# Recurrence phase start-up: the x and B/C loads split into chunk 0 and the rest, and the first chunk's gated-delta decay tables shared between Pool and Vector

A Trainium2 kernel in raw Bass, reviewed for correctness before it was run.

## The reference

~~~python
import math
import jax, jax.numpy as jnp
from jax import lax
import numpy as np
D_MODEL = 1024
BATCH = 1
SEQ = 1024
DEPTH = 1
DEC_BATCH = 8
DEC_SEQ = 8
PAST_LEN = 8192
PAGE_SIZE = 128
N_META = 16
H_A = 4
DK_A = 128
DV_A = 128
D_QK_A = H_A * DK_A
D_A = H_A * DV_A
D_QKV_A = 2 * D_QK_A + D_A
CONV_A = 4
H_B = 8
P_B = 64
D_B = H_B * P_B
G_B = 2
N_B = 128
D_XBC = D_B + 2 * G_B * N_B
CONV_B = 4
D_C = 512
CONV_C = 3
D_MIX = D_A + D_B + D_C
CHUNK = 64
PROJ_SPLITS = (D_QKV_A, D_A, H_A, H_A, D_XBC, D_B, H_B, D_C, D_C, D_C)
D_PROJ = D_QKV_A + D_A + 2 * H_A + D_XBC + D_B + H_B + 3 * D_C
N_EGROUPS = 4
EXP_PER_GROUP = 4
N_EXPERTS = N_EGROUPS * EXP_PER_GROUP
TOP_K = 2
D_FF_E = 256
EPS = 1e-6
kernel_name = "hymba_gdn_ssd_shortconv_hmoe_step"
def rmsnorm(x, w):
    xf = x.astype(jnp.float32)
    y = xf * lax.rsqrt(jnp.mean(xf * xf, axis=-1, keepdims=True) + EPS)
    return (y * w.astype(jnp.float32)).astype(x.dtype)
def l2norm(x):
    return x * lax.rsqrt(jnp.sum(x * x, axis=-1, keepdims=True) + EPS)
def causal_conv(u, hist, w):
    width, L = w.shape[0], u.shape[1]
    up = jnp.concatenate([hist.astype(u.dtype), u], axis=1)
    y = up[:, 0:L] * w[0]
    for i in range(1, width):
        y = y + up[:, i:i + L] * w[i]
    return y, up[:, L:]
def chunk_len(L):
    return CHUNK if L % CHUNK == 0 else L
def to_chunks(t, c):
    b, L, h = t.shape[:3]
    return t.reshape(b, L // c, c, h, *t.shape[3:]).swapaxes(2, 3)
def from_chunks(t):
    b, n, h, c = t.shape[:4]
    return t.swapaxes(2, 3).reshape(b, n * c, h, *t.shape[4:])
def decay_matrix(G):
    c = G.shape[-1]
    mask = jnp.tril(jnp.ones((c, c), bool))
    return jnp.exp(jnp.where(mask, G[..., :, None] - G[..., None, :], -jnp.inf))
def gdn_chunked(q, k, v, beta, g, S0):
    c = chunk_len(q.shape[1])
    q, k, v, beta, g = (to_chunks(t, c) for t in (q, k, v, beta, g))
    G = jnp.cumsum(g, axis=-1)
    dec = decay_matrix(G)
    strict = jnp.tril(jnp.ones((c, c), q.dtype), -1)
    kb = k * beta[..., None]
    A = jnp.eye(c, dtype=q.dtype) + jnp.einsum('bnhid,bnhjd->bnhij', kb, k) * dec * strict
    rhs = jnp.concatenate([v * beta[..., None], kb * jnp.exp(G)[..., None]], axis=-1)
    sol = lax.linalg.triangular_solve(A, rhs, left_side=True, lower=True, unit_diagonal=True)
    dv = v.shape[-1]
    U, Wk = sol[..., :dv], sol[..., dv:]
    qk = jnp.einsum('bnhid,bnhjd->bnhij', q, k) * dec
    qg = q * jnp.exp(G)[..., None]
    g_last = G[..., -1]
    kd = k * jnp.exp(g_last[..., None] - G)[..., None]
    def step(S, xs):
        u, wk, qg_c, qk_c, kd_c, gl = xs
        w = u - jnp.einsum('bhck,bhkv->bhcv', wk, S)
        o = jnp.einsum('bhck,bhkv->bhcv', qg_c, S) + jnp.einsum('bhij,bhjv->bhiv', qk_c, w)
        S = jnp.exp(gl)[..., None, None] * S + jnp.einsum('bhck,bhcv->bhkv', kd_c, w)
        return S, o
    xs = tuple(jnp.moveaxis(t, 1, 0) for t in (U, Wk, qg, qk, kd, g_last))
    S, o = lax.scan(step, S0, xs)
    return from_chunks(jnp.moveaxis(o, 0, 1)), S
def ssd_chunked(xdt, g, Bh, Ch, h0):
    c = chunk_len(xdt.shape[1])
    xdt, g, Bh, Ch = (to_chunks(t, c) for t in (xdt, g, Bh, Ch))
    G = jnp.cumsum(g, axis=-1)
    dec = decay_matrix(G)
    cb = jnp.einsum('bnhis,bnhjs->bnhij', Ch, Bh) * dec
    y_diag = jnp.einsum('bnhij,bnhjp->bnhip', cb, xdt)
    g_last = G[..., -1]
    dS = jnp.einsum('bnhjs,bnhjp->bnhps', Bh * jnp.exp(g_last[..., None] - G)[..., None], xdt)
    def step(h, xs):
        ds, gl = xs
        return jnp.exp(gl)[..., None, None] * h + ds, h
    hT, h_starts = lax.scan(step, h0, (jnp.moveaxis(dS, 1, 0), jnp.moveaxis(g_last, 1, 0)))
    h_starts = jnp.moveaxis(h_starts, 0, 1)
    y = y_diag + jnp.einsum('bnhis,bnhps->bnhip', Ch * jnp.exp(G)[..., None], h_starts)
    return from_chunks(y), hT
def run_segments(core, seq_args, state, seg_lens):
    outs, start = [], 0
    for L in seg_lens:
        o, state = core(*(a[:, start:start + L] for a in seq_args), state)
        outs.append(o)
        start += L
    return jnp.concatenate(outs, axis=1), state
def token_mixers(hn, hist_a, hist_b, hist_c, s_a, s_b, seg_lens, w_in, conv_a_w, a_log_a,
                 dt_bias_a, onorm_a_w, conv_b_w, conv_b_b, a_log_b, dt_bias_b, d_skip_b,
                 onorm_b_w, conv_c_w, w_out):
    f32 = jnp.float32
    bsz, L, _ = hn.shape
    proj = jnp.einsum('bld,dp->blp', hn, w_in)
    qkv_a, z_a, b_a, a_a, xbc_b, z_b, dt_b, h_c, c_c, b_c = jnp.split(
        proj, np.cumsum(PROJ_SPLITS)[:-1].tolist(), axis=-1)
    qkv, new_hist_a = causal_conv(qkv_a, hist_a, conv_a_w)
    qkv = jax.nn.silu(qkv).astype(f32)
    q, k, v = jnp.split(qkv, [D_QK_A, 2 * D_QK_A], axis=-1)
    q = l2norm(q.reshape(bsz, L, H_A, DK_A)) * (DK_A ** -0.5)
    k = l2norm(k.reshape(bsz, L, H_A, DK_A))
    v = v.reshape(bsz, L, H_A, DV_A)
    beta = jax.nn.sigmoid(b_a.astype(f32))
    g_a = -jnp.exp(a_log_a.astype(f32)) * jax.nn.softplus(a_a.astype(f32) + dt_bias_a.astype(f32))
    o_a, s_a = run_segments(gdn_chunked, (q, k, v, beta, g_a), s_a.astype(f32), seg_lens)
    o_a = rmsnorm(o_a, onorm_a_w) * jax.nn.silu(z_a.astype(f32).reshape(bsz, L, H_A, DV_A))
    o_a = o_a.reshape(bsz, L, D_A).astype(hn.dtype)
    xbc, new_hist_b = causal_conv(xbc_b, hist_b, conv_b_w)
    xbc = jax.nn.silu(xbc + conv_b_b).astype(f32)
    xs, Bm, Cm = jnp.split(xbc, [D_B, D_B + G_B * N_B], axis=-1)
    xs = xs.reshape(bsz, L, H_B, P_B)
    Bh = jnp.repeat(Bm.reshape(bsz, L, G_B, N_B), H_B // G_B, axis=2)
    Ch = jnp.repeat(Cm.reshape(bsz, L, G_B, N_B), H_B // G_B, axis=2)
    dt = jax.nn.softplus(dt_b.astype(f32) + dt_bias_b.astype(f32))
    g_b = -jnp.exp(a_log_b.astype(f32)) * dt
    y_b, s_b = run_segments(ssd_chunked, (xs * dt[..., None], g_b, Bh, Ch), s_b.astype(f32), seg_lens)
    y_b = (y_b + d_skip_b.astype(f32)[:, None] * xs).reshape(bsz, L, D_B) * jax.nn.silu(z_b.astype(f32))
    y_b = rmsnorm(y_b.reshape(bsz, L, G_B, D_B // G_B), onorm_b_w.reshape(G_B, D_B // G_B))
    y_b = y_b.reshape(bsz, L, D_B).astype(hn.dtype)
    y_c, new_hist_c = causal_conv(c_c * h_c, hist_c, conv_c_w)
    y_c = b_c * y_c
    mixed = jnp.concatenate([o_a, y_b, y_c], axis=-1)
    out = jnp.einsum('blm,md->bld', mixed, w_out)
    return out, new_hist_a, new_hist_b, new_hist_c, s_a, s_b
def hier_moe(h, w_router_g, w_router_e, w_gate, w_up, w_down):
    f32 = jnp.float32
    p_grp = jax.nn.softmax(jnp.einsum('bld,dg->blg', h, w_router_g).astype(f32), axis=-1)
    g_idx = jnp.argmax(p_grp, axis=-1)
    g_hot = jax.nn.one_hot(g_idx, N_EGROUPS, dtype=f32)
    p_top = jnp.sum(p_grp * g_hot, axis=-1)
    le = jnp.einsum('bld,de->ble', h, w_router_e).astype(f32)
    le = le.reshape(*le.shape[:2], N_EGROUPS, EXP_PER_GROUP)
    le_sel = jnp.einsum('blge,blg->ble', le, g_hot)
    top_v, top_i = lax.top_k(jax.nn.softmax(le_sel, axis=-1), TOP_K)
    top_v = top_v / jnp.sum(top_v, axis=-1, keepdims=True)
    e_idx = g_idx[..., None] * EXP_PER_GROUP + top_i
    comb = jnp.einsum('blke,blk->ble', jax.nn.one_hot(e_idx, N_EXPERTS, dtype=f32),
                      top_v * p_top[..., None])
    hg = jnp.einsum('bld,edf->blef', h, w_gate)
    hu = jnp.einsum('bld,edf->blef', h, w_up)
    act = jax.nn.silu(hg) * hu * comb.astype(h.dtype)[..., None]
    return jnp.einsum('blef,efd->bld', act, w_down)
def trunk_layer(x, hist_a, hist_b, hist_c, s_a, s_b, seg_lens, mix_w, moe_w, norm1_w, norm2_w):
    m, hist_a, hist_b, hist_c, s_a, s_b = token_mixers(
        rmsnorm(x, norm1_w), hist_a, hist_b, hist_c, s_a, s_b, seg_lens, *mix_w)
    x = x + m
    x = x + hier_moe(rmsnorm(x, norm2_w), *moe_w)
    return x, (s_a.astype(x.dtype), hist_a, s_b.astype(x.dtype), hist_b, hist_c)
def stack_layers(states, i):
    return jnp.stack([s[i] for s in states], axis=0)
def setup_inputs(seed: int = 0) -> dict:
    key = jax.random.key(seed)
    ks = iter(jax.random.split(key, 40))
    f32 = jnp.float32
    def nrm(shape, scale):
        return jax.random.normal(next(ks), shape, f32) * scale
    def gain(shape):
        return 1.0 + nrm(shape, 0.02)
    def a_log(shape):
        return jnp.log(jax.random.uniform(next(ks), shape, f32, 1.0, 16.0))
    def dt_bias(shape):
        dt = jnp.exp(jax.random.uniform(next(ks), shape, f32, math.log(1e-3), math.log(1e-1)))
        return dt + jnp.log(-jnp.expm1(-dt))
    return {
        'x_prompt': nrm((BATCH, SEQ, D_MODEL), 1.0),
        'x_sample': nrm((DEC_BATCH, DEC_SEQ, D_MODEL), 1.0),
        'state_gdn': nrm((DEPTH, DEC_BATCH, H_A, DK_A, DV_A), 0.5),
        'state_gdn_conv': nrm((DEPTH, DEC_BATCH, CONV_A - 1, D_QKV_A), 1.0),
        'state_ssd': nrm((DEPTH, DEC_BATCH, H_B, P_B, N_B), 0.5),
        'state_ssd_conv': nrm((DEPTH, DEC_BATCH, CONV_B - 1, D_XBC), 1.0),
        'state_sconv': nrm((DEPTH, DEC_BATCH, CONV_C - 1, D_C), 1.0),
        'meta_tokens': nrm((N_META, D_MODEL), 1.0),
        'norm1_w': gain((DEPTH, D_MODEL)),
        'w_in': nrm((DEPTH, D_MODEL, D_PROJ), D_MODEL ** -0.5),
        'conv_a_w': nrm((DEPTH, CONV_A, D_QKV_A), CONV_A ** -0.5),
        'a_log_a': a_log((DEPTH, H_A)),
        'dt_bias_a': dt_bias((DEPTH, H_A)),
        'onorm_a_w': gain((DEPTH, DV_A)),
        'conv_b_w': nrm((DEPTH, CONV_B, D_XBC), CONV_B ** -0.5),
        'conv_b_b': nrm((DEPTH, D_XBC), 0.02),
        'a_log_b': a_log((DEPTH, H_B)),
        'dt_bias_b': dt_bias((DEPTH, H_B)),
        'd_skip_b': gain((DEPTH, H_B)),
        'onorm_b_w': gain((DEPTH, D_B)),
        'conv_c_w': nrm((DEPTH, CONV_C, D_C), CONV_C ** -0.5),
        'w_out': nrm((DEPTH, D_MIX, D_MODEL), D_MIX ** -0.5),
        'norm2_w': gain((DEPTH, D_MODEL)),
        'w_router_g': nrm((DEPTH, D_MODEL, N_EGROUPS), D_MODEL ** -0.5),
        'w_router_e': nrm((DEPTH, D_MODEL, N_EXPERTS), D_MODEL ** -0.5),
        'w_gate': nrm((DEPTH, N_EXPERTS, D_MODEL, D_FF_E), D_MODEL ** -0.5),
        'w_up': nrm((DEPTH, N_EXPERTS, D_MODEL, D_FF_E), D_MODEL ** -0.5),
        'w_down': nrm((DEPTH, N_EXPERTS, D_FF_E, D_MODEL), D_FF_E ** -0.5),
        'final_norm_w': gain((D_MODEL,)),
    }
def reference(x_prompt, x_sample, state_gdn, state_gdn_conv, state_ssd, state_ssd_conv, state_sconv,
              meta_tokens, norm1_w, w_in, conv_a_w, a_log_a, dt_bias_a, onorm_a_w, conv_b_w, conv_b_b,
              a_log_b, dt_bias_b, d_skip_b, onorm_b_w, conv_c_w, w_out, norm2_w, w_router_g,
              w_router_e, w_gate, w_up, w_down, final_norm_w):
    bp = x_prompt.shape[0]
    dtp = x_prompt.dtype
    meta = jnp.broadcast_to(meta_tokens.astype(dtp)[None], (bp, N_META, x_prompt.shape[2]))
    x_p = jnp.concatenate([meta, x_prompt], axis=1)
    x_s = x_sample
    seg_p = (N_META, x_prompt.shape[1])
    seg_s = (x_sample.shape[1],)
    new_p, new_s = [], []
    for l in range(DEPTH):
        mix_w = (w_in[l], conv_a_w[l], a_log_a[l], dt_bias_a[l], onorm_a_w[l], conv_b_w[l], conv_b_b[l],
                 a_log_b[l], dt_bias_b[l], d_skip_b[l], onorm_b_w[l], conv_c_w[l], w_out[l])
        moe_w = (w_router_g[l], w_router_e[l], w_gate[l], w_up[l], w_down[l])
        x_p, st_p = trunk_layer(
            x_p, jnp.zeros((bp, CONV_A - 1, D_QKV_A), dtp), jnp.zeros((bp, CONV_B - 1, D_XBC), dtp),
            jnp.zeros((bp, CONV_C - 1, D_C), dtp), jnp.zeros((bp, H_A, DK_A, DV_A), jnp.float32),
            jnp.zeros((bp, H_B, P_B, N_B), jnp.float32), seg_p, mix_w, moe_w, norm1_w[l], norm2_w[l])
        x_s, st_s = trunk_layer(
            x_s, state_gdn_conv[l], state_ssd_conv[l], state_sconv[l], state_gdn[l], state_ssd[l],
            seg_s, mix_w, moe_w, norm1_w[l], norm2_w[l])
        new_p.append(st_p)
        new_s.append(st_s)
    y_prompt = rmsnorm(x_p, final_norm_w)[:, N_META:]
    y_sample = rmsnorm(x_s, final_norm_w)
    return (y_prompt, y_sample,
            stack_layers(new_p, 0), stack_layers(new_p, 1), stack_layers(new_p, 2),
            stack_layers(new_p, 3), stack_layers(new_p, 4),
            stack_layers(new_s, 0), stack_layers(new_s, 1), stack_layers(new_s, 2),
            stack_layers(new_s, 3), stack_layers(new_s, 4))
_drawn_inputs = setup_inputs
def setup_inputs(seed=0):
    import zlib
    import numpy as np
    out = dict(_drawn_inputs(seed))
    spreads = {}
    factors = {'onorm_a_w': 5.591,
     'd_skip_b': 6.497,
     'onorm_b_w': 3.195,
     'norm2_w': 2.756,
     'final_norm_w': 2.739}
    for name, (base, spread) in spreads.items():
        noise = np.random.default_rng([zlib.crc32(name.encode()), seed]).standard_normal(out[name].shape)
        drawn = base * np.exp(spread * noise) if base else spread * noise
        out[name] = __import__('jax').numpy.asarray(drawn.astype(out[name].dtype))
    for name, factor in factors.items():
        out[name] = (out[name] * factor).astype(out[name].dtype)
    return out
~~~

## The kernel before

This version passed the check below.

Parts that the change does not touch are left out, as marked.

~~~python
from contextlib import ExitStack
import numpy as np
import concourse.bass as bass
from concourse import mybir
F32 = mybir.dt.float32
F32R = mybir.dt.float32r
ALU = mybir.AluOpType
ACT = mybir.ActivationFunctionType
AX = mybir.AxisListType
P = 128
D = 1024
KD = D // P
N_META, SEQ = 16, 1024
TP = N_META + SEQ
NSEQ, LSEQ = 8, 8
TS = NSEQ * LSEQ
T = TP + TS
NT, TW = 3, T // 3
HA, DK = 4, 128
HB, PB, GB, NB = 8, 64, 2, 128
CH = 104
NCH = TP // CH
W_A, W_C = 4, 3
NCONV, NZ, NC = 20, 8, 4
HIST = W_A - 1
RAW = HIST + TP + NSEQ * (HIST + LSEQ)
CONVW = RAW - HIST
HISTC = W_C - 1
RAWC = HISTC + TP + NSEQ * (HISTC + LSEQ)
CONVWC = RAWC - HISTC
NE, NG, EPG, FF, TOPK = 16, 4, 4, 256, 2
NMIX = 12
NQKV = 3 * HA
EPS = 1e-6
NEG = -1e30
ROW_G = 32
NR = 12
TAIL = TP - 2 * TW
# ... lines 39 to 43 left out
class Memory:
    def __init__(self, nc, stack):
        self.nc, self.stack = nc, stack
    def sb(self, name, shape, dt=F32):
        return self.stack.enter_context(self.nc.sbuf_tensor(name, shape, dt))
    def ps(self, name, shape, dt=F32):
        return self.stack.enter_context(self.nc.psum_tensor(name, shape, dt))
    def sem(self, name):
        return self.stack.enter_context(self.nc.semaphore(name))
# ... lines 53 to 56 left out
PARTS = ((0, 1), (1, 0), (0, 0))
# ... lines 58 to 62 left out
class Gates:
# ... lines 64 to 109 left out
    def constants(self, dve):
        dve.memset(self.mask, 1.0).then_inc(self.set, 1)
        dve.wait_ge(self.set, 4)
        dve.memset(self.mask[:, 0:TP].rearrange("p (c t) -> p c t", t=CH)[:, :, 0:1], 0.0).then_inc(self.set, 1)
        dve.memset(samples(self.mask, TP, LSEQ, 0, 1), 0.0).then_inc(self.set, 1)
    def arithmetic_1(self, dve, ps_free):
# ... lines 116 to 132 left out
    def arithmetic_3(self, dve):
# ... lines 134 to 137 left out
        dve.wait_ge(done, 6)
        dve.scalar_tensor_tensor(y[gr, :], u[gr, :], -1.0, y[gr, :], ALU.add, ALU.subtract).then_inc(done, 1)
    def arithmetic_4(self, dve):
        gr, y, u, d, mask = self.gr, self.y, self.u, self.d, self.mask
# ... lines 142 to 148 left out
    def arithmetic_6(self, dve):
# ... lines 150 to 153 left out
        dve.wait_ge(done, 10)
        dve.tensor_tensor(d[gr, :], d[gr, :], y[gr, :], ALU.subtract).then_inc(done, 1)
        dve.wait_ge(done, 11)
        dve.scalar_tensor_tensor(rows_c[gr, :], rows_c[gr, :], 0.0, d[gr, :], ALU.max, ALU.add).then_inc(done, 1)
    def arithmetic_7(self, dve):
# ... lines 159 to 166 left out
        for start, length in ((0, CH), (TP, LSEQ)):
# ... lines 168 to 170 left out
            dve.tensor_tensor(o, g[:, :, length - 1:length].to_broadcast(list(g.shape)), g,
                              ALU.subtract).then_inc(done, 1)
def put_raw(op, dst, src, hist_n):
    op(dst[:, hist_n:hist_n + TW], src[:, 0, 0:TW], (0, TW))
# ... lines 175 to 182 left out
def projection_phase(nc, io, hn, gates, q, kv, rows, ones, masks, xbc_dram, z_dram, yc_dram):
    with ExitStack() as stack:
# ... lines 185 to 222 left out
        NB_ALL = NCONV + NZ + 3 * NC
        I_X, I_Z, I_C = NQKV // 2, NCONV // 2, (NCONV + NZ) // 2
        FIRST_C = NCONV + NZ
# ... lines 226 to 232 left out
        with nc.Block() as block:
            @block.sync
            def _(sp):
                sp.dma_start(w1[:], io["norm1_w"]).then_inc(w1_loaded, 16)
                for i in range(4):
                    sp.dma_start(x[:, 2 * i:2 * i + 2, :], io["xT"][:, 2 * i:2 * i + 2, :]).then_inc(x_loaded[i], 16)
                    if i in (0, 2):
                        sp.dma_start(w[:, i // 2], io["w_in"][i // 2]).then_inc(w_loaded[i // 2], 16)
# ... lines 241 to 296 left out
            def _(act):
# ... lines 298 to 301 left out
                for k in range(KD):
                    act.wait_ge(x_loaded[k // 2], 16)
                    act.activation(hn[0][:, k, :], x[:, k, :], ACT.Copy, scale=w1[:, k:k + 1]).then_inc(x_hi, 1)
                    if k >= 2:
# ... lines 306 to 409 left out
            def _(dve):
# ... lines 411 to 417 left out
                for h in range(2):
                    dve.sem_inc(conv_done[h], 1)
                    dve.sem_inc(raw_done[h], 1)
                dve.wait_ge(w1_loaded, 16)
                for k in range(KD):
                    dve.wait_ge(x_hi, k + 1)
                    dve.scalar_tensor_tensor(hn[1][:, k, :], x[:, k, :], w1[:, k:k + 1], hn[0][:, k, :].bitcast(F32),
                                             ALU.mult, ALU.subtract).then_inc(x_lo, 1)
                    if k in (0, 5):
                        h = k // 5
# ... lines 428 to 435 left out
                dve.wait_ge(mean, 4)
                dve.sem_inc(craw_done, 1)
                dve.sem_inc(yc_done, 1)
                dve.sem_inc(ctail_done, 1)
                def convolve(i, h):
                    dve.wait_ge(proj_done[h], i + 1)
# ... lines 442 to 445 left out
                    dve.wait_ge(raw_done[h], i + 2)
                    dve.sem_inc(ps_free[h], 1)
                    dve.wait_ge(hist_done[h], i + 2)
                    dve.wait_ge(silu_done[h], i + 1)
# ... lines 450 to 481 left out
                for h in range(2):
                    dve.wait_ge(conv_done[h], I_Z + 1)
                    dve.wait_ge(tail_done[h], I_Z + 1)
                    dve.sem_inc(z_done[h], 1)
                with dve.Fori(I_Z, I_C) as i:
                    for h in range(2):
# ... lines 488 to 492 left out
                        dve.wait_ge(raw_done[h], i + 2)
                        dve.sem_inc(ps_free[h], 1)
                dve.wait_ge(silu_done[0], I_Z + 1)
                for h in range(2):
                    dve.wait_ge(z_done[h], I_C - I_Z + 1)
                for b in range(3 * NC):
                    i, h = divmod(FIRST_C + b, 2)
                    c = b // 3
                    if b % 3 == 0:
# ... lines 502 to 505 left out
                        dve.wait_ge(h_done, 2 * c + 1)
                        dve.sem_inc(ps_free[h], 1)
                        dve.tensor_tensor(raw[:, 0, 0:T], raw[:, 0, 0:T], rb[:], ALU.mult).then_inc(h_done, 1)
                    if b < 3 * NC - 2:
# ... lines 510 to 520 left out
                    if b % 3 == 1:
# ... lines 522 to 528 left out
                        dve.wait_ge(craw_done, c + 2)
                        dve.sem_inc(ps_free[h], 1)
                        dve.wait_ge(chist_done, c + 2)
                        dve.tensor_scalar(y[:, 0, 0:CONVWC], raw[:, 1, 0:CONVWC], taps_c[:, c, 0:1], None,
# ... lines 533 to 537 left out
                    if b % 3 == 2:
# ... lines 539 to 550 left out
                        dve.wait_ge(ctapped, (c + 1) * (W_C + 1))
                        dve.sem_inc(ps_free[h], 1)
                        dve.tensor_tensor(o, o, rb[:], ALU.mult).then_inc(yc_done, 1)
                dve.wait_ge(summed, KD + NQK)
                dve.scalar_tensor_tensor(by_tile(product), sums[0:HA], EPS, by_tile(rows[0][0:HA, :]), ALU.add,
                                         ALU.mult).then_inc(mean, 1)
class Steps:
    def __init__(self, m, name, names, before=()):
        self.sem, self.names, self.n, self.before = m.sem(name), names, len(names), list(before)
    def at(self, r, name):
# ... lines 561 to 563 left out
        return len(self.before) + r * self.n + self.names.index(name) + 1
def bc(col, n):
    return col.unsqueeze(2).to_broadcast([col.shape[0], col.shape[1], n])
R_G, R_SSD, R_Q, R_K, R_B, NROWS = 0, 4, 12, 16, 20, 24
class Columns:
    def __init__(self, m):
        self.a, self.b = m.sb("col_a", [CH, NCH + 1, 4, NR]), m.sb("col_b", [CH, NCH + 1, 2, NR])
        self.er, self.xd = m.sb("col_er", [CH, NCH + 1, NR]), m.sb("col_xd", [CH, NCH + 1, HB])
        self.root = m.sb("col_root", [CH, NCH + 1, HA])
    def of(self, c, n=CH):
        a, b = self.a[0:n, c], self.b[0:n, c]
        return dict(ssd=a[:, 1, HA:NR], sub=a[:, 2, 0:HA], add=a[:, 3, 0:HA], dt=b[:, 1, HA:NR],
                    kd=self.er[0:n, c, 0:HA], xd=self.xd[0:n, c], root=self.root[0:n, c])
REC_PE = ["kk", "k", "qk", "m2_0", "m2t0", "m2_1", "m2t1", "xt", "m4_0", "m4t0", "r1_0", "m4_1", "m4t1", "r1_1", "btcb",
# ... lines 578 to 580 left out
REC_DVE = ["m16_0", "mt0", "m16_1", "mt1", "lm", "m2t0", "m2t1", "r0_0", "r0_1", "qkt", "m4t0", "r1_0", "m4t1", "r1_1",
           "kg", "xdt", "xdd", "r2_0", "r2_1", "r3_0", "r3_1", "cbt", "rhs", "yt0", "vv0", "yt1", "vv1", "qg", "sy_state", "sy", "sy_sum", "z1_0", "z1_1", "ss", "z2_0", "z2_1", "w0", "w1", "s0", "s1"]
REC_ACT = ["vb", "kd", "m2_0", "m2_1", "eb", "eb_g", "egs", "m4_0", "m4_1", "bt", "m8_0", "m8_1", "y0", "y1", "t_exp", "d_exp",
           "y2_0", "y2t0", "y2_1", "y2t1", "rhs", "y4_0", "y4_1", "s_exp", "o0", "o1"]
REC_POOL = ["q", "t", "qm", "tm", "d", "doff", "d16", "s", "sm"]
def recurrence_phase(nc, io, qkv, x, bcs, rows, columns, ahead, g_dram, masks, xbc_dram):
    L, HP, HPG = CH, HA // 2, HB // GB
    queries, keys, values = qkv
    rows_a, rows_b, rows_c = rows
    with ExitStack() as stack:
# ... lines 591 to 594 left out
        decayed = m.sem("rc_decayed")
        gs_loaded, gg_loaded, eb_loaded = m.sem("rc_gs"), m.sem("rc_gg"), m.sem("rc_ebl")
        x_loaded, b_loaded, moved = m.sem("rc_xl"), m.sem("rc_bl"), m.sem("rc_moved")
        const_loaded = m.sem("rc_const")
        dve_set, rows_done, rows_sent = m.sem("rc_set"), m.sem("rc_rows"), m.sem("rc_sent")
        turned, cols_done, cols_exp = m.sem("rc_turned"), m.sem("rc_cols"), m.sem("rc_colexp")
        def sb(name, shape):
            return m.sb("rc_" + name, shape)
        heads = [L, HA, L]
        CB = 4
        eps = sb("eps", [64, 1])
        spare = sb("spare", [64, 3])
        neg16, neg_off, neg16_t = sb("neg16", [L, L]), sb("negoff", [L, L]), sb("neg16t", [L, L])
        gb, eb = sb("gb", [L, NROWS - R_SSD, L]), sb("eb", [P, R_B, L])
        dec_t, dec = sb("dect", [L, R_B - R_SSD, L]), sb("dec", [L, 2 * HA, L])
# ... lines 610 to 622 left out
        X, Y, Z = (5, 0), (6, 1), (7, 2)
        K, V, KK, QK = bank[1], bank[2], bank[3], bank[4]
# ... lines 625 to 638 left out
        dec_s, dec_q, dec_k = dec_t[:, 0:HB], dec_t[:, HB:HB + HA], dec_t[:, HB + HA:]
        gb_s, gb_q, gb_k, gb_b = gb[:, 0:HB], gb[:, HB:HB + HA], gb[:, HB + HA:HB + 2 * HA], gb[:, HB + 2 * HA:]
        dec_16, dec_off = dec[:, 0:HA], dec[:, HA:]
        def pair(g):
            return slice(g * HP, (g + 1) * HP)
        def over(mask, n):
            return mask.unsqueeze(1).to_broadcast([L, n, L])
        def tokens(ap, c):
            return ap[:, :, c * CH:(c + 1) * CH]
        def waiter(eng):
            def wait(steps, c, name):
                if c >= 0:
                    eng.wait_ge(steps.sem, steps.at(c, name))
            return wait
        block = stack.enter_context(nc.Block())
        @block.sync
        def _(sp):
            wait = waiter(sp)
            def load_gs(c):
                wait(q, c - 1, "s")
                sp.dma_start(gb_s, g_dram[R_SSD:R_Q, c * CH:(c + 1) * CH].partition_broadcast(L)
                             ).then_inc(gs_loaded, 16)
            def load_gg(c):
                wait(q, c - 1, "d")
                sp.dma_start(gb[:, HB:], g_dram[R_Q:, c * CH:(c + 1) * CH].partition_broadcast(L)
                             ).then_inc(gg_loaded, 16)
            def load_eb(c):
                wait(v, c - 1, "sy_state")
                if c:
                    sp.wait_ge(decayed, 2 * c)
                cut = slice(c * CH, (c + 1) * CH)
                sp.dma_start(eb[:], g_dram[0:R_B, cut].partition_broadcast(P)).then_inc(eb_loaded, 16)
                for half in range(2):
                    sp.dma_start(egs[half * PB:(half + 1) * PB], g_dram[R_SSD + half:R_Q:2, cut].partition_broadcast(PB)
                                 ).then_inc(eb_loaded, 16)
            sp.dma_start(x[:], xbc_dram[0:4].rearrange("b p t -> p b t")).then_inc(x_loaded, 16)
            sp.dma_start(bcs[:], xbc_dram[4:8].rearrange("b p t -> p b t")).then_inc(b_loaded, 16)
            sp.dma_start(skip[:], io["d_skip"]).then_inc(const_loaded, 16)
            load_gs(0)
            sp.wait_ge(rows_done, 5)
            sp.dma_start(g_dram[R_K:R_B], rows_a[96:96 + HA, :]).then_inc(rows_sent, 16)
            sp.dma_start(g_dram[R_B:], rows_a[64:64 + HA, :]).then_inc(rows_sent, 16)
            sp.dma_start(g_dram[R_Q:R_K], rows_b[96:96 + HA, :]).then_inc(rows_sent, 16)
            sp.wait_ge(rows_sent, 48)
            load_gg(0)
            load_eb(0)
            for c in range(1, NCH):
                load_gg(c)
                load_gs(c)
                load_eb(c)
                if c == 3:
                    sp.dma_start(ahead.gb[:], g_dram[:, TP:T].partition_broadcast(P)).then_inc(ahead.gb_loaded, 16)
            wait(v, NCH - 1, "s1")
            sp.dma_start(io["new_gdn_p"], S[:]).then_inc(moved, 16)
            sp.dma_start(io["new_ssd_p"], SS[:]).then_inc(moved, 16)
            sp.wait_ge(moved, 32)
        @block.gpsimd
        def _(pool):
            wait = waiter(pool)
            def gdn_tables(c):
                col = columns.of(c)
                wait(v, c - 1, "lm")
                wait(v, c - 1, "qkt")
                pool.wait_ge(gg_loaded, 16 * (c + 1))
                pool.tensor_tensor(dec_q, gb_q, bc(col["sub"], L), ALU.subtract).then_inc(q.sem, 1)
                pool.tensor_tensor(dec_k, gb_k, bc(col["sub"], L), ALU.subtract).then_inc(q.sem, 1)
                wait(q, c, "q")
                pool.tensor_tensor(dec_q, dec_q, over(neg_t, HA), ALU.add).then_inc(q.sem, 1)
                wait(q, c, "t")
                pool.tensor_tensor(dec_k, dec_k, over(neg16_t[:], HA), ALU.add).then_inc(q.sem, 1)
                pool.tensor_tensor(dec_16, bc(col["add"], L), gb_b, ALU.subtract).then_inc(q.sem, 1)
                wait(q, c, "d")
                pool.tensor_tensor(dec_off, dec_16, over(neg_off[:], HA), ALU.add).then_inc(q.sem, 1)
                pool.tensor_tensor(dec_16, dec_16, over(neg16[:], HA), ALU.add).then_inc(q.sem, 1)
            def ssd_tables(c):
                wait(v, c - 1, "cbt")
                pool.wait_ge(gs_loaded, 16 * (c + 1))
                pool.tensor_tensor(dec_s, gb_s, bc(columns.of(c)["ssd"], L), ALU.subtract).then_inc(q.sem, 1)
                wait(q, c, "s")
                pool.tensor_tensor(dec_s, dec_s, over(neg_t, HB), ALU.add).then_inc(q.sem, 1)
            pool.wait_ge(dve_set, 12)
            pool.wait_ge(cols_done, 1)
            def decay(c):
                wait(a, c, "eb_g")
                wait(v, c - 1, "s1")
                wait(v, c - 1, "ss")
                pool.tensor_tensor(S1[:], S[:], eb[:, R_G:R_SSD, L - 1:L].to_broadcast([P, HA, DK]), ALU.mult
                                   ).then_inc(decayed, 1)
                pool.tensor_tensor(SS1[:], SS[:], eb[:, R_SSD:R_Q, L - 1:L].to_broadcast([P, HB, PB]), ALU.mult
                                   ).then_inc(decayed, 1)
            ssd_tables(0)
            gdn_tables(0)
            pool.wait_ge(dve_set, 3)
            for c in range(1, NCH):
                gdn_tables(c)
                ssd_tables(c)
                decay(c - 1)
            decay(NCH - 1)
        @block.scalar
        def _(act):
            wait = waiter(act)
            def copy(dst, src):
                act.copy(dst, src).then_inc(a.sem, 1)
            def take(name, dst, bank_of, c, g):
# ... lines 743 to 764 left out
            for c in range(NCH + 1):
                n = CH if c < NCH else TS
                act.wait_ge(turned, c + 1)
                at = bank[c % CB][0:n, :].rearrange("p (r c) -> p r c", c=32)
                act.copy(columns.a[0:n, c], at[:, 0:4, 0:NR])
                act.copy(columns.b[0:n, c], at[:, 5:10:4, 0:NR]).then_inc(cols_done, 1)
            act.wait_ge(cols_done, NCH + 1)
            act.activation(columns.root[:], columns.a[:, :, 0, 0:HA], ACT.Ln).then_inc(cols_exp, 1)
            act.wait_ge(cols_exp, 1)
            act.activation(columns.er[:], columns.b[:, :, 0, :], ACT.Exp).then_inc(cols_exp, 1)
            act.activation(columns.root[:], columns.root[:], ACT.Exp, scale=-0.5).then_inc(cols_exp, 1)
            act.wait_ge(cols_exp, 3)
            ssd_exp(0)
            gdn_exp(0)
            for c in range(NCH):
                col = columns.of(c)
                wait(p, c, "v")
                wait(v, c - 1, "rhs")
# ... lines 783 to 816 left out
        def _(dve):
            wait = waiter(dve)
            def tt_(dst, x, z, op):
                dve.tensor_tensor(dst, x, z, op).then_inc(v.sem, 1)
            q0, q1, q2, q3 = (slice(a, a + HA) for a in (0, 32, 64, 96))
            dve.scalar_tensor_tensor(rows_a[q3, :], rows_b[q2, :], -0.5, rows_c[q2, :], ALU.mult, ALU.add).then_inc(rows_done, 1)
            dve.scalar_tensor_tensor(rows_a[q2, :], rows_b[q2, :], 0.5, rows_c[q2, :], ALU.mult, ALU.add).then_inc(rows_done, 1)
            dve.scalar_tensor_tensor(rows_b[q3, :], rows_b[q3, :], -0.5, rows_c[q3, :], ALU.mult, ALU.add).then_inc(rows_done, 1)
            dve.scalar_tensor_tensor(rows_b[q1, :], rows_b[q0, :], -0.5, rows_c[q0, :], ALU.mult, ALU.add).then_inc(rows_done, 1)
            dve.wait_ge(rows_done, 4)
            dve.sem_inc(rows_done, 1)
            dve.memset(eps[:], DK * EPS).then_inc(dve_set, 1)
            dve.memset(S[:], 0.0).then_inc(dve_set, 1)
            dve.memset(SS[:], 0.0).then_inc(dve_set, 1)
            dve.memset(columns.a[:, NCH], 1.0).then_inc(dve_set, 1)
            dve.memset(columns.b[:, NCH], 0.0).then_inc(dve_set, 1)
            dve.tensor_scalar(neg16[:], same16, -NEG, NEG, ALU.mult, ALU.add).then_inc(dve_set, 1)
            dve.tensor_scalar(neg_off[:], same16, NEG, None, ALU.mult).then_inc(dve_set, 1)
            dve.wait_ge(dve_set, 7)
            dve.tensor_tensor(neg16_t[:], neg16[:], neg_t, ALU.add).then_inc(dve_set, 1)
            dve.tensor_tensor(neg_off[:], neg_off[:], neg, ALU.add).then_inc(dve_set, 1)
            dve.wait_ge(dve_set, 9)
            dve.tensor_tensor(neg16[:], neg16[:], neg, ALU.add).then_inc(dve_set, 1)
            dve.scalar_tensor_tensor(neg16_t[:], ident, NEG, neg16_t[:], ALU.mult, ALU.add).then_inc(dve_set, 1)
            dve.wait_ge(dve_set, 11)
            dve.sem_inc(dve_set, 1)
            dve.wait_ge(cols_exp, 2)
            dve.tensor_tensor(columns.xd[:], columns.b[:, :, 1, HA:NR], columns.er[:, :, HA:NR], ALU.mult
                              ).then_inc(dve_set, 1)
            dve.wait_ge(dve_set, 13)
            dve.wait_ge(const_loaded, 16)
            dve.wait_ge(b_loaded, 16)
            dve.wait_ge(x_loaded, 16)
            for c in range(NCH):
                col = columns.of(c)
                def add(name, dst, bank_of, other, g):
                    wait(p, c, f"{name}{g}")
                    tt_(dst[:, pair(g), :], sq_(bank[bank_of[g]]), other[:, pair(g), :], ALU.add)
                def take(name, dst, bank_of, g, view=sq_):
                    wait(p, c, f"{name}{g}")
                    dve.tensor_copy(dst[:, pair(g), :], view(bank[bank_of[g]])).then_inc(v.sem, 1)
                def minus(dst, table, hs):
                    dve.scalar_tensor_tensor(dst[:, hs, :], kk_ps[:, hs, :], -1.0, table[:, hs, :], ALU.mult,
                                             ALU.mult).then_inc(v.sem, 1)
                wait(a, c, "d_exp")
                wait(p, c, "kk")
                for g in range(2):
                    minus(M16, dec_16, pair(g))
                    minus(mt, dec_k, pair(g))
                minus(lm, dec_off, slice(0, HA))
                take("m2t", m2t, (Z[0], X[0]), 0)
                take("m2t", m2t, (Z[0], X[0]), 1)
                for g in range(2):
                    tt_(r0[:, pair(g), :], mt[:, pair(g), :], over(ident, HP), ALU.add)
                wait(p, c, "qk")
                tt_(qkt[:], sq_(QK, HA), dec_q, ALU.mult)
                for g in range(2):
                    take("m4t", m4t, Z, g)
                    add("r1_", r1, X, r0, g)
                wait(a, c, "eb_g")
                tt_(kg[:], tokens(keys, c), eb[:, R_K:R_B], ALU.mult)
                wait(p, c, "xt")
                tt_(xdt[:], xt_ps, bc(col["dt"], PB), ALU.mult)
                tt_(xdd[:], xt_ps, bc(col["xd"], PB), ALU.mult)
                for g in range(2):
                    add("r2_", r2, Z, r1, g)
                for g in range(2):
                    add("r3_", r3, X, r2, g)
                wait(p, c, "btcb")
# ... lines 886 to 892 left out
                wait(a, c, "vb")
                tt_(rhs[:], vb[:], wide(K, HA), ALU.subtract)
                for g in range(2):
                    take("yt", yt, X, g)
                    tt_(vv[:, pair(g), :], sq_(bank[X[g]]), over(ident, HP), ALU.add)
                tt_(qg[:], tokens(queries, c), eb[:, R_Q:R_K], ALU.mult)
                wait(p, c, "sy_state")
# ... lines 900 to 902 left out
                for n in range(4):
                    xn = x[:, n:n + 1, c * CH:(c + 1) * CH]
                    ins = dve.scalar_tensor_tensor(xn, xn, skip[:, n:n + 1], sy_ps[:, n:n + 1, :], ALU.mult, ALU.add)
                ins.then_inc(v.sem, 1)
# ... lines 907 to 917 left out
                for g in range(2):
                    wait(p, c, f"ds{g}")
                    tt_(S[:, pair(g), :], (KK, QK)[g][:, 0:HP * DK].rearrange("p (h t) -> p h t", h=HP),
                        S1[:, pair(g), :], ALU.add)
        @block.tensor
        def _(pe):
            wait = waiter(pe)
            def products(dst, lhs, rhs_, hs, first=True, last=True):
                for j, h in enumerate(hs):
                    mm = pe.matmul(dst[:, j, :], lhs[:, h, :], rhs_[:, h, :], start=first, stop=last)
                return mm
            def turn(dst, src, n):
                for h in range(n):
                    mm = pe.transpose(dst[:, h, :], src[:, h, :], full)
                mm.then_inc(p.sem, 1)
            def prod(b, lhs, rhs_, g, view=sq_):
                products(view(bank[b]), lhs, rhs_, range(g * HP, (g + 1) * HP)).then_inc(p.sem, 1)
            pe.wait_ge(rows_done, 5)
            for c in range(NCH + 1):
                n, lo = (CH, c * CH) if c < NCH else (TS, TP)
                if c >= CB:
                    pe.wait_ge(cols_done, c - CB + 1)
                for i, row in enumerate(rows):
                    mm = pe.transpose(bank[c % CB][0:n, i * P:(i + 1) * P], row[:, lo:lo + n], full)
                mm.then_inc(turned, 1)
            pe.wait_ge(cols_done, NCH + 1)
            turn(wide(V, HA), tokens(values, 0), HA)
            pe.wait_ge(dve_set, 3)
            pe.wait_ge(x_loaded, 16)
            pe.wait_ge(b_loaded, 16)
            for c in range(NCH):
                kc, qc, bcc = tokens(keys, c), tokens(queries, c), tokens(bcs, c)
                all_heads = range(HA)
                wait(v, c - 1, "s0")
                products(kk_ps, kc, kc, all_heads).then_inc(p.sem, 1)
                wait(v, c - 1, "w1")
                turn(wide(K, HA), kc, HA)
                wait(v, c - 1, "s1")
                products(sq_(QK, HA), kc, qc, all_heads).then_inc(p.sem, 1)
                for g, (b, bt_) in enumerate(((Y[0], Z[0]), (X[1], X[0]))):
                    wait(v, c, f"mt{g}")
                    if g == 1:
                        wait(a, c - 1, "o1")
                    prod(b, mt, M16, g)
                    prod(bt_, M16, mt, g)
                wait(v, c, "lm")
                for n in range(4):
                    mm = pe.transpose(KK[0:L, n * P:(n + 1) * P], x[:, n, c * CH:(c + 1) * CH], full)
                mm.then_inc(p.sem, 1)
                wait(v, c, "m2t1")
                wait(a, c, "m2_1")
                for g in range(2):
                    prod(Y[g], m2t, m2, g)
                    prod(Z[g], m2, m2t, g)
                    wait(v, c, f"r0_{g}")
                    prod(X[g], m2, r0, g)
                wait(v, c, "qkt")
                for g in range(GB):
                    pe.transpose(bt_ps[:, g, :], bcc[:, g, :], full)
                for g in range(GB):
                    mm = pe.matmul(cb_ps[:, g, :], bcc[:, g, :], bcc[:, GB + g, :], start=True, stop=True)
                mm.then_inc(p.sem, 1)
                for g in range(2):
                    wait(a, c, f"m4_{g}")
                    wait(v, c, f"r1_{g}")
                    prod(Y[g], m4t, m4, g)
                    prod(Z[g], m4, r1, g)
# ... lines 985 to 1003 left out
                W = HPG * PB
# ... lines 1005 to 1044 left out
SAM_PE = ["kk", "k", "v", "qk", "m2", "m2t", "bt", "xt", "cb", "ks", "m4", "r1", "o_state", "r2", "w", "sy_state", "sy",
          "o", "y_turned", "o_turned"] + [f"ds{h}" for h in range(HA)] + ["sds0_0", "sds0_1", "sds1_0", "sds1_1"]
SAM_DVE = ["sub_b", "neg_b", "sub_k", "sub_q", "sub_s", "neg_k", "neg_qs", "kg", "m", "mt", "r0", "vb", "qkt", "kd",
# ... lines 1048 to 1050 left out
SAM_ACT = ["dec", "eb", "dec_t", "eg", "m2", "bt", "m4", "o", "o_back"]
SAM_POOL = ["k_st", "zero", "v_st", "b_st", "x_st"]
# ... lines 1053 to 1055 left out
def sampled_phase(nc, io, qkv, x, bcs, columns, ahead, masks):
    L, HPG = TS, HB // GB
    queries, keys, values = qkv
    W = HPG * PB
    with ExitStack() as stack:
# ... lines 1061 to 1083 left out
        SS = sb("ss", [P, NSEQ, HB, PB])
        sspread = apart[0:L].rearrange("p h s -> p (h s)")[:, 0:NSEQ * W].rearrange("p (b w) -> p b w", b=NSEQ)
        bank = [m.ps(f"ds_ps{i}", [P, 512]) for i in range(8)]
        col = columns.of(NCH, TS)
        def sq_(i):
            return bank[i][0:L, 0:HA * L].rearrange("p (h t) -> p h t", h=HA)
# ... lines 1090 to 1099 left out
        dec_s, dec_q, dec_k = dec_t[:, 0:HB], dec_t[:, HB:HB + HA], dec_t[:, HB + HA:]
        def over(mask, n):
            return mask.unsqueeze(1).to_broadcast([L, n, L])
        def sampled(ap):
# ... lines 1104 to 1123 left out
        def _(pool):
            pool.tensor_copy(kst[:], sampled(keys)).then_inc(q.sem, 1)
            pool.memset(apart[:], 0.0).then_inc(q.sem, 1)
            pool.tensor_copy(vst[:], sampled(values)).then_inc(q.sem, 1)
            pool.tensor_copy(bst[:], sampled(bcs[:, 0:GB])).then_inc(q.sem, 1)
            pool.tensor_copy(xst[:], sampled(x)).then_inc(q.sem, 1)
        @block.scalar
# ... lines 1131 to 1154 left out
        def _(dve):
# ... lines 1156 to 1165 left out
            dve.wait_ge(gb_loaded, 16)
            tt_(dec[:], bc(col["add"], L), gb[0:L, R_B:], ALU.subtract)
            wait(v, "sub_b")
            tt_(dec[:], dec[:], over(neg, HA), ALU.add)
            tt_(dec_k, gb[0:L, R_K:R_B], bc(col["sub"], L), ALU.subtract)
            tt_(dec_q, gb[0:L, R_Q:R_K], bc(col["sub"], L), ALU.subtract)
            tt_(dec_s, gb[0:L, R_SSD:R_Q], bc(col["ssd"], L), ALU.subtract)
            wait(v, "sub_k")
            dve.wait_ge(neg_set, 1)
            tt_(dec_k, dec_k, over(neg_k[:], HA), ALU.add)
            wait(v, "sub_s")
            tt_(dec_t[:, 0:NR], dec_t[:, 0:NR], over(neg_t, NR), ALU.add)
            wait(a, "eb")
            wait(q, "zero")
# ... lines 1180 to 1185 left out
            wait(v, "mt")
            tt_(r0[:], mt[:], over(ident, HA), ALU.add)
            wait(p, "v")
            tt_(vb[:], wide(2), bc(col["root"], DK), ALU.mult)
            wait(p, "qk")
            tt_(qkt[:], sq_(4), dec_q, ALU.mult)
            wait(p, "k")
            tt_(kd[:], wide(1), bc(col["kd"], DK), ALU.mult)
            wait(p, "m2t")
            dve.tensor_copy(m2t[:], sq_(5)).then_inc(v.sem, 1)
            wait(p, "xt")
            tt_(xdt[:], xt_ps, bc(col["dt"], PB), ALU.mult)
            tt_(xdd[:], xt_ps, bc(col["xd"], PB), ALU.mult)
            wait(p, "cb")
            for g in range(GB):
# ... lines 1201 to 1206 left out
            wait(v, "vb")
            tt_(rhs[:], vb[:], wide(0), ALU.subtract)
            wait(p, "r1")
            tt_(r1[:], sq_(5), r0[:], ALU.add)
            wait(p, "o_state")
            dve.tensor_copy(by_seq[:, 0:GB], seqs(sampled(bcs[:, GB:]))).then_inc(v.sem, 1)
            wait(v, "r1")
            wait(p, "r2")
# ... lines 1215 to 1360 left out
BLK = 128
NBLK = (TOPK * T - 2) // BLK + NE
SLOTS = NBLK * BLK
SPARES = 4
NTILE = -(-T // P)
NL = NG + NE
MIX_ORDER = ((0, 0), (1, 0), (0, 1))
# ... lines 1368 to 1372 left out
def mix_phase(nc, io, q, x, z_dram, yc_dram, masks, ones, lg, h2_dram, x2_dram):
    LAND = 3
# ... lines 1375 to 1662 left out
T_NEXT, T_HERE, T_NEED, T_THERE, T_LOAD = range(5)
def expert_phase(nc, io, ex, lg, idx_in, idx_out, slot_w, tab, masks, ones, h2_dram, x2_dram):
    R, YB, IN_FLIGHT = NBLK, 3, 3
    NT9, NK = NTILE, TOPK * NTILE
    with ExitStack() as stack:
# ... lines 1668 to 1722 left out
        def _(sp):
# ... lines 1724 to 1750 left out
            for t in range(NTILE):
                n = tile_rows(t)
                sp.dma_start(x[t][0:n, :], x2_dram[t * P:t * P + n, :]).then_inc(x_loaded[t], 16)
            for t in range(NTILE):
                n = tile_rows(t)
                sp.wait_ge(x_loaded[t], 16)
                sp.wait_ge(done, 2 * t + 2)
                sp.dma_start(io["y"][t * P:t * P + n, :], x[t][0:n, :]).then_inc(out_sent, 16)
# ... lines 1759 to 1861 left out
        def _(act):
# ... lines 1863 to 1924 left out
            for t in range(NTILE):
                n = tile_rows(t)
                act.wait_ge(x_loaded[t], 16)
                if t:
                    act.wait_ge(rooted, 2 * t)
# ... lines 1930 to 1933 left out
        def _(dve):
            def split_win(r, g):
# ... lines 1936 to 1938 left out
                dve.tensor_tensor(win_r[1][:, r % 2, ks, :], landed(win, here)[:, ks, :],
                                  win_r[0][:, r % 2, ks, :].bitcast(F32), ALU.subtract).then_inc(win_lo, 1)
            def take_x(r):
                for g in range(2):
                    dve.wait_ge(ht_hi, 2 * r + g + 1)
                    dve.tensor_tensor(ht[1][:, r % 2, 4 * g:4 * g + 4, :], ps_t[:, g, :].rearrange("p (k c) -> p k c", k=4),
                                      ht[0][:, r % 2, 4 * g:4 * g + 4, :].bitcast(F32), ALU.subtract).then_inc(ht_lo, 1)
            count = [0]
            def link(ins):
# ... lines 1948 to 1958 left out
            link(dve.tensor_reduce(mx[:], lg[:, :, 0:NG], AX.X, ALU.max))
            dve.tensor_tensor(e[:], lg[:, :, 0:NG], wide(mx[:], NG), ALU.subtract).then_inc(ready, 1)
            dve.wait_ge(made, 3)
            link(dve.tensor_copy(tok[:], tok_i[:]))
# ... lines 1963 to 1979 left out
            link(dve.tensor_reduce(mx[:], ls[:], AX.X, ALU.max))
            dve.tensor_tensor(ls[:], ls[:], wide(mx[:], EPG), ALU.subtract).then_inc(ready, 1)
            dve.wait_ge(back, 2)
            link(dve.tensor_reduce(s[:], ls[:], AX.X, ALU.add))
# ... lines 1984 to 2024 left out
            link(dve.scalar_tensor_tensor(ge[:], step[:].unsqueeze(1).to_broadcast([P, NK, NBLK + 1]), float(BLK),
                                          slot[:].unsqueeze(2).to_broadcast([P, NK, NBLK + 1]), ALU.mult, ALU.is_le))
            dve.tensor_tensor(hi_hot[:], ge[:, :, 0:NBLK], ge[:, :, 1:NBLK + 1], ALU.subtract).then_inc(dve_s, 1)
            count[0] += 1
            link(dve.tensor_reduce(hi[:].unsqueeze(2), ge[:, :, 1:NBLK + 1], AX.X, ALU.add))
# ... lines 2030 to 2076 left out
            for r in range(R):
# ... lines 2078 to 2086 left out
                if r < R:
                    dve.wait_ge(at_hi, r + 1)
                    dve.tensor_tensor(at[1][:, r % 2], ps_a[:, r % 2, 0:FF].rearrange("p (f c) -> p f c", f=2),
                                      at[0][:, r % 2].bitcast(F32), ALU.subtract).then_inc(at_lo, 1)
                if r + 1 < R:
                    split_win(r + 1, 1)
                if r < R:
                    here = dve.value_load(tab[0:1, T_HERE, r:r + 1], min_val=0, max_val=1)
                    dve.wait_ge(wdn_hi, r + 1)
                    dve.tensor_tensor(wdn_r[1][:, r % 2], landed(wdn, here), wdn_r[0][:, r % 2].bitcast(F32),
                                      ALU.subtract).then_inc(wdn_lo, 1)
            dve.wait_ge(w_loaded, 16)
            for t in range(NTILE):
# ... lines 2100 to 2102 left out
                dve.wait_ge(done, 2 * t + 1)
                dve.wait_ge(x_loaded[t], 16)
                dve.scalar_tensor_tensor(x[t][0:n, :], x[t][0:n, :], q[0:n, t:t + 1], wf[0:n, :], ALU.mult,
                                         ALU.mult).then_inc(done, 1)
def program(nc, io):
    def dram(name, *shape):
        return nc.dram_tensor(name, shape, F32, kind="Internal").ap()
    z_dram, yc_dram, g_dram = dram("z_rows", NZ, P, T), dram("yc_rows", NC, P, T), dram("g_rows", NROWS, T)
    xbc_dram, x2_dram, h2_dram = dram("xbc_rows", NCONV - NQKV, P, T), dram("x2_rows", T + SPARES * P, D), dram("h2_rows", T, D)
    with ExitStack() as stack:
# ... lines 2113 to 2115 left out
        with ExitStack() as mixers:
            q = mixers.enter_context(nc.sbuf_tensor("q", [P, HA, T], F32, side="right"))
            with ExitStack() as inner:
# ... lines 2119 to 2126 left out
                x = mixers.enter_context(nc.sbuf_tensor("x", [P, 4, T], F32, side="right"))
# ... lines 2128 to 2165 left out
def lay_out(x):
# ... lines 2167 to 2181 left out
    alog[ROW_G:ROW_G + HA, 0], alog[ROW_G + HA:ROW_G + NR, 0] = f("a_log_a")[0], f("a_log_b")[0]
    def columns(v):
        return v.reshape(-1, P).T
    def stationary(v, n):
# ... lines 2186 to 2210 left out
OUTPUTS = {
# ... lines 2212 to 2214 left out
def kernel(**inputs):
# ... lines 2216 to 2219 left out
    io = {n: nc.dram_tensor("in_" + n, a.shape, F32, kind="ExternalInput").ap() for n, a in arrays.items()}
    io |= {n: nc.dram_tensor(n, s, F32, kind="ExternalOutput").ap() for n, s in OUTPUTS.items()}
# ... lines 2222 to 2237 left out
~~~

## The change

The change shortens the time before the recurrence can start its first chunk. The sync queue fetches only the first 104 tokens of `x` and `bcs` up front, sends the gate rows and chunk 0's broadcasts, and fetches the remaining columns afterwards; TensorE and VectorE wait for the second part when they reach chunk 1. For chunk 0 the `dec_16` and `dec_off` tables move from GpSimd to VectorE, which is idle then. GpSimd waits for those results and raises its step semaphore three times, so the step numbering stays unchanged.

~~~diff
--- before.py
+++ after.py
@@ -670,19 +670,21 @@
                 sp.dma_start(eb[:], g_dram[0:R_B, cut].partition_broadcast(P)).then_inc(eb_loaded, 16)
                 for half in range(2):
                     sp.dma_start(egs[half * PB:(half + 1) * PB], g_dram[R_SSD + half:R_Q:2, cut].partition_broadcast(PB)
                                  ).then_inc(eb_loaded, 16)
-            sp.dma_start(x[:], xbc_dram[0:4].rearrange("b p t -> p b t")).then_inc(x_loaded, 16)
-            sp.dma_start(bcs[:], xbc_dram[4:8].rearrange("b p t -> p b t")).then_inc(b_loaded, 16)
+            load_gs(0)
+            sp.dma_start(x[:, :, 0:CH], xbc_dram[0:4, :, 0:CH].rearrange("b p t -> p b t")).then_inc(x_loaded, 16)
+            sp.dma_start(bcs[:, :, 0:CH], xbc_dram[4:8, :, 0:CH].rearrange("b p t -> p b t")).then_inc(b_loaded, 16)
             sp.dma_start(skip[:], io["d_skip"]).then_inc(const_loaded, 16)
-            load_gs(0)
             sp.wait_ge(rows_done, 5)
             sp.dma_start(g_dram[R_K:R_B], rows_a[96:96 + HA, :]).then_inc(rows_sent, 16)
             sp.dma_start(g_dram[R_B:], rows_a[64:64 + HA, :]).then_inc(rows_sent, 16)
             sp.dma_start(g_dram[R_Q:R_K], rows_b[96:96 + HA, :]).then_inc(rows_sent, 16)
             sp.wait_ge(rows_sent, 48)
             load_gg(0)
             load_eb(0)
+            sp.dma_start(x[:, :, CH:], xbc_dram[0:4, :, CH:].rearrange("b p t -> p b t")).then_inc(x_loaded, 16)
+            sp.dma_start(bcs[:, :, CH:], xbc_dram[4:8, :, CH:].rearrange("b p t -> p b t")).then_inc(b_loaded, 16)
             for c in range(1, NCH):
                 load_gg(c)
                 load_gs(c)
                 load_eb(c)
@@ -705,8 +707,13 @@
                 wait(q, c, "q")
                 pool.tensor_tensor(dec_q, dec_q, over(neg_t, HA), ALU.add).then_inc(q.sem, 1)
                 wait(q, c, "t")
                 pool.tensor_tensor(dec_k, dec_k, over(neg16_t[:], HA), ALU.add).then_inc(q.sem, 1)
+                if c == 0:
+                    pool.wait_ge(rows_done, 8)
+                    for _ in range(3):
+                        pool.sem_inc(q.sem, 1)
+                    return
                 pool.tensor_tensor(dec_16, bc(col["add"], L), gb_b, ALU.subtract).then_inc(q.sem, 1)
                 wait(q, c, "d")
                 pool.tensor_tensor(dec_off, dec_16, over(neg_off[:], HA), ALU.add).then_inc(q.sem, 1)
                 pool.tensor_tensor(dec_16, dec_16, over(neg16[:], HA), ALU.add).then_inc(q.sem, 1)
@@ -846,10 +853,19 @@
             dve.wait_ge(dve_set, 13)
             dve.wait_ge(const_loaded, 16)
             dve.wait_ge(b_loaded, 16)
             dve.wait_ge(x_loaded, 16)
+            dve.wait_ge(cols_done, 1)
+            dve.wait_ge(gg_loaded, 16)
+            dve.tensor_tensor(dec_16, bc(columns.of(0)["add"], L), gb_b, ALU.subtract).then_inc(rows_done, 1)
+            dve.wait_ge(rows_done, 6)
+            dve.tensor_tensor(dec_off, dec_16, over(neg_off[:], HA), ALU.add).then_inc(rows_done, 1)
+            dve.tensor_tensor(dec_16, dec_16, over(neg16[:], HA), ALU.add).then_inc(rows_done, 1)
             for c in range(NCH):
                 col = columns.of(c)
+                if c == 1:
+                    dve.wait_ge(b_loaded, 32)
+                    dve.wait_ge(x_loaded, 32)
                 def add(name, dst, bank_of, other, g):
                     wait(p, c, f"{name}{g}")
                     tt_(dst[:, pair(g), :], sq_(bank[bank_of[g]]), other[:, pair(g), :], ALU.add)
                 def take(name, dst, bank_of, g, view=sq_):
@@ -947,8 +963,11 @@
             pe.wait_ge(b_loaded, 16)
             for c in range(NCH):
                 kc, qc, bcc = tokens(keys, c), tokens(queries, c), tokens(bcs, c)
                 all_heads = range(HA)
+                if c == 1:
+                    pe.wait_ge(x_loaded, 32)
+                    pe.wait_ge(b_loaded, 32)
                 wait(v, c - 1, "s0")
                 products(kk_ps, kc, kc, all_heads).then_inc(p.sem, 1)
                 wait(v, c - 1, "w1")
                 turn(wide(K, HA), kc, HA)
~~~

## The check

The check is the build for the chip, then a run in the instruction-level simulator with its race detector on. The run must end, and the outputs must be finite and agree with the reference within bounds. The ways it can end:

A. it passes
B. a data race: two accesses to the same memory (SBUF, PSUM or DRAM) that nothing orders, a PSUM bank conflict among them
C. a semaphore race: a wait that different increments can meet, or an increment or clear that is not ordered with a wait and can change what the wait sees
D. deadlock or hang: instructions wait on each other for ever, whether the build finds the cycle, the simulator stops, or the run times out
E. NaN or inf turns up in an output or on the way
F. wrong values: finite, but they differ from the reference by more than the check allows
G. a read of memory that was never written or still holds another tile's data, or an access out of bounds
H. the build refuses the kernel: no space, an operand or instruction that the hardware rules do not allow, or a check of the builder such as low-precision accumulation
I. the chip stops the program with an error

## The review, before the run

**x_loaded and b_loaded.** Each semaphore now serves two DMAs. The first is `x[:, :, 0:CH]`, issued near the top of the sync program. The second is `x[:, :, CH:]`, issued after `load_eb(0)`. Each adds 16. VectorE and TensorE wait for 16 before chunk 0 and for 32 at `c == 1`.

The wait for 32 needs both transfers and is sound. The wait for 16 is sound only if the second DMA cannot add anything before the first is complete.

Between the two issues the sync engine waits for `rows_done` 5, which comes from four VectorE row operations that do not depend on `x`. It also waits for `rows_sent` 48, which covers only the three row DMAs. `load_gg(0)` and `load_eb(0)` skip their waits because c - 1 is negative. Nothing waits for `x_loaded` 16 or `b_loaded` 16 before the second pair is issued.

Both pairs can therefore be in flight together, and 16 can be made of the second DMA's increments. The Trainium skill's DMA page says that completion is not FIFO per issuing engine and asks for one semaphore per in-flight slot. The older code keeps to that, or awaits the DMAs that share a semaphore only at their full total. The projection phase uses `x_loaded[i]` and `w_loaded[i // 2]`. `gs_loaded` and `gg_loaded` reissue only after a consumer's step. `rows_sent` and `moved` are awaited only at their full totals.

**q.sem in `gdn_tables(0)`.** With `ssd_tables(0)` first, the counts run s 1, sm 2, q 3, t 4, qm 5, tm 6, d 7, doff 8, d16 9. Pool has waited for `t`, so 4 is certain. The two adds that give 5 and 6 may still be running when Pool reaches `pool.wait_ge(rows_done, 8)`.

That wait proves only VectorE's work. VectorE's chain needs `cols_exp`, the loads and `gg_loaded`, and none of Pool's adds. `pool.sem_inc` is a sequencer action, and the skill's PSUM page says such an increment does not wait for earlier engine work to finish. The count can go 4 + 3 = 7 while `qm` and `tm` are pending, so a waiter for `tm` at 6 could exponentiate an unmasked `dec_k`.

Elsewhere the code guards this idiom, for example `dve.wait_ge(rows_done, 4)` before `dve.sem_inc(rows_done, 1)`. Here a wait for `tm` is missing.

**rows_done.** Four engine increments, a wait for 4, one `sem_inc` to 5, then 6, 7 and 8 from VectorE. The waits at 5, 6 and 8 each have one meaning. Safe.

**dec_16 and dec_off.** The second step waits for 6. The in-place `dec_16` write follows the `dec_off` read on the same engine, as it did on Pool in the version that passed. `neg16` and `neg_off` are complete by `dve_set` 11, and `columns` by `cols_done` 1 and `cols_exp` 2. Likely safe.

**gb reuse.** `load_gg(1)` waits for `d` at 7. Even with early increments, q and t are done and VectorE has read `gb_b` before any `sem_inc`. The data is safe.

**Deadlock.** The row operations release the row DMAs and TensorE's turns. Those give ACT's exponentials, then VectorE's tables, then Pool, then ACT's `d_exp`. VectorE's added waits need nothing later than itself. No cycle.

**Shapes and coverage.** The two pieces of each tensor cover 0..103 and 104..T - 1 without overlap. VectorE's in-place update of chunk 0 is disjoint from the second DMA. The visible readers in the recurrence use only chunk c and wait for 32 at c = 1. The arithmetic and dtypes are the same expressions as before, so the numerics are unchanged.

**Least trusted place.** The wait for `x_loaded` 16, and its twin on `b_loaded`, while a second DMA on the same semaphore may be in flight. The `q.sem` filler increments come next. Simulated timing would probably give correct numbers, but a detector that follows ordering should object to the semaphores. A memory race report is the nearest alternative.

Chances: A 15%, B 8%, C 72%, D 1%, E 1%, F 1%, G 1%, H 1%, I 0%.

Forecast: C

## The result

The version failed with a semaphore race.

~~~text
SemaphoreRace: PE (I-3517) waits for semaphore $163 rc_xl >= 16, which can be met by SP (I-1696) (incremented it to 16) and also by SP (I-1708) (incremented it to 32): on hardware the wait may pass after either.
~~~

## The repair

A later version passed the same check. Against the failing version:

~~~diff
--- before.py
+++ after.py
@@ -676,18 +676,20 @@
             sp.dma_start(bcs[:, :, 0:CH], xbc_dram[4:8, :, 0:CH].rearrange("b p t -> p b t")).then_inc(b_loaded, 16)
             sp.dma_start(skip[:], io["d_skip"]).then_inc(const_loaded, 16)
             sp.wait_ge(rows_done, 5)
             sp.dma_start(g_dram[R_K:R_B], rows_a[96:96 + HA, :]).then_inc(rows_sent, 16)
             sp.dma_start(g_dram[R_B:], rows_a[64:64 + HA, :]).then_inc(rows_sent, 16)
             sp.dma_start(g_dram[R_Q:R_K], rows_b[96:96 + HA, :]).then_inc(rows_sent, 16)
             sp.wait_ge(rows_sent, 48)
             load_gg(0)
             load_eb(0)
+            sp.wait_ge(x_loaded, 16)
+            sp.wait_ge(b_loaded, 16)
             sp.dma_start(x[:, :, CH:], xbc_dram[0:4, :, CH:].rearrange("b p t -> p b t")).then_inc(x_loaded, 16)
             sp.dma_start(bcs[:, :, CH:], xbc_dram[4:8, :, CH:].rearrange("b p t -> p b t")).then_inc(b_loaded, 16)
             for c in range(1, NCH):
                 load_gg(c)
                 load_gs(c)
                 load_eb(c)
                 if c == 3:
                     sp.dma_start(ahead.gb[:], g_dram[:, TP:T].partition_broadcast(P)).then_inc(ahead.gb_loaded, 16)
             wait(v, NCH - 1, "s1")
@@ -703,18 +705,19 @@
                 wait(v, c - 1, "qkt")
                 pool.wait_ge(gg_loaded, 16 * (c + 1))
                 pool.tensor_tensor(dec_q, gb_q, bc(col["sub"], L), ALU.subtract).then_inc(q.sem, 1)
                 pool.tensor_tensor(dec_k, gb_k, bc(col["sub"], L), ALU.subtract).then_inc(q.sem, 1)
                 wait(q, c, "q")
                 pool.tensor_tensor(dec_q, dec_q, over(neg_t, HA), ALU.add).then_inc(q.sem, 1)
                 wait(q, c, "t")
                 pool.tensor_tensor(dec_k, dec_k, over(neg16_t[:], HA), ALU.add).then_inc(q.sem, 1)
                 if c == 0:
+                    wait(q, c, "tm")
                     pool.wait_ge(rows_done, 8)
                     for _ in range(3):
                         pool.sem_inc(q.sem, 1)
                     return
                 pool.tensor_tensor(dec_16, bc(col["add"], L), gb_b, ALU.subtract).then_inc(q.sem, 1)
                 wait(q, c, "d")
                 pool.tensor_tensor(dec_off, dec_16, over(neg_off[:], HA), ALU.add).then_inc(q.sem, 1)
                 pool.tensor_tensor(dec_16, dec_16, over(neg16[:], HA), ALU.add).then_inc(q.sem, 1)
             def ssd_tables(c):
~~~

## Which parts matter

Each of these was run through the same check:

- only the part of the repair at lines 685 to 685 (from `sp.dma_start(x[:, :, CH:], xbc_dram[0:4, :, CH:].rearrange("b p t -> p`) of the failing version: failed with a semaphore race ("SemaphoreRace: Pool (I-1814) increments semaphore 158:rc_pool from 6 to 7 and is not ordered after Activation (I-2073)'s wait for it >= 6, which can be met by Pool (I-1810) (incremented it to 5), Pool (I-1812) (incremented it to 6) and also by Pool (I-1810) (incremented it to 5) and this update: on hardware the wait may pass after either.")
- only the part of the repair at lines 712 to 712 (from `pool.wait_ge(rows_done, 8)`) of the failing version: failed with a semaphore race, as before

## Why

The change splits one load into two and puts both halves on one semaphore. The sync engine issues `sp.dma_start(x[:, :, 0:CH], ...).then_inc(x_loaded, 16)` near the top of its program. After `load_eb(0)` it issues `sp.dma_start(x[:, :, CH:], ...).then_inc(x_loaded, 16)`. The `bcs` pair does the same with `b_loaded`.

TensorE waits once with `pe.wait_ge(x_loaded, 16)` before chunk 0 and again at 32 when `c == 1`. The first wait must mean that chunk 0's columns have landed. It means that only if the second DMA cannot add to the count before the first has finished.

Between the two issues the sync engine waits for `rows_done` 5 and `rows_sent` 48. The first comes from VectorE's row operations, the second from the three row DMAs. `load_gg(0)` and `load_eb(0)` wait for nothing on `x`. So both `x` DMAs may be in flight while PE still waits for 16.

The message says this. `rc_xl` is `x_loaded`, and the two increments it lists, to 16 and to 32, are by value the first and second `x` DMA.

A second fault was hidden behind the first. For chunk 0 Pool's semaphore counts two steps from `ssd_tables(0)`, two subtractions to 4, and two adds to 5 and 6. Then `pool.sem_inc(q.sem, 1)` runs three times. The last of its own steps that Pool had waited for was `t`, and `rows_done` 8 stands for VectorE's work. The adds that bring 5 and 6 were therefore not known to be complete, and a sequencer increment could stand in for one of them. A wait for 6 could pass without the `neg16_t` add to `dec_k`.

The run with only the sync part of the repair shows this fault. Its message names Pool's increments to 5 and 6 and an increment from 6 to 7. By the count above that is the first `sem_inc`. It is not ordered after ScalarE's wait for 6, which fits `tm`.

The repair has two parts, and the runs show that both are needed.

- `sp.wait_ge(x_loaded, 16)` and `sp.wait_ge(b_loaded, 16)` before the second pair. The first pair has landed completely before the second can add, so 16 has one meaning. Without this part the check fails as before.
- `wait(q, c, "tm")` before the fillers. The count is already 6 by real engine completions, so the fillers can supply only 7, 8 and 9. Without it the check fails on `rc_pool`.

Both are cures rather than a silencing, because each makes the awaited value depend on the work it stands for. The whole repair passed.

The waits for 32 at `c == 1`, the table operations on VectorE, the `rows_done` waits at 6 and 8 and the slicing at `CH` stay as they were in the passing version. So none of them had to change to clear either message.

The evidence does not settle whether the `b_loaded` wait alone is required, since no run removes only that line. By the code it has the same shape as `x_loaded`. Two semaphores for the two halves of each load would also separate the meanings; that variant is not run. Part of `Steps.at` and ScalarE's wait are among the lines left out, so tying 6 to `tm` rests on the count and on its agreement with the message.

## On a chip

Both faults can do harm on a chip: the Trainium skill's "DMA: Bandwidth & Descriptors" page reports stale data when two in-flight DMAs share one semaphore, and here PE could read chunk 0 columns of `x` that have not landed. The early Pool increments could likewise let ScalarE read a `dec_k` without its mask. How often either would happen is not shown. The wait for the row DMAs lies between the two `x` issues, which makes that bad order less likely but does not exclude it. VectorE's three table operations depend on none of Pool's adds, and nothing printed shows which finish first.

## The review in hindsight

The review was right. The deciding step was to list what the sync engine awaits between the two issues on one semaphore, and to find that "Nothing waits for `x_loaded` 16 or `b_loaded` 16 before the second pair is issued." Then it compared this with the code's own habit of reissuing on a semaphore only after a consumer's step.

It also worked out the second fault with numbers: "The count can go 4 + 3 = 7 while `qm` and `tm` are pending", and "Here a wait for `tm` is missing." The partial run reported exactly that race, and the repair added exactly that wait.

Its order of trust, the loads first and the fillers next, matches the order in which the checker found them.

## What to carry to other kernels

When a load is split in two, ask what stops the second transfer's increments from meeting a wait meant for the first; look for a wait on the first total before the second issue, a wait on a consumer's step that follows its own wait for the first, or separate semaphores for the halves. When an engine raises its own step semaphore to keep a numbering, check that it has waited for the last real step before the filler. Fix all such places at once: each partial repair here still failed, one of them on a race that the first message did not mention.
